# A change to a kernel

A Trainium2 kernel in Tile. Each change is traced through the code before it is run; then its result is given, and at the end why.

## The inputs

From the reference program:

~~~python
D_MODEL = 2048
BATCH = 1
SEQ = 256
DEPTH = 1
D_MIX = D_MODEL
ATTN_WIDTH = D_MIX // 2
SSM_WIDTH = D_MIX - ATTN_WIDTH
DIFF_HEAD_DIM = 64
N_DIFF_HEADS = ATTN_WIDTH // (2 * DIFF_HEAD_DIM)
SSM_GROUP = 16
N_SSM_GROUPS = SSM_WIDTH // SSM_GROUP
SSM_STATE = 64
D_FF = ((8 * D_MODEL) // 3 + 255) // 256 * 256
Q_BLOCK = 128
DT_MIN = 1e-3
DT_MAX = 1e-1
LN_EPS = 1e-5
RMS_EPS = 1e-5
DEEPNORM_ALPHA = (2 * DEPTH) ** 0.25
DEEPNORM_BETA = (8 * DEPTH) ** -0.25
FFN_RES_WEIGHT = 0.5
N_SUBLAYERS = 3
IN_COLS = 3 * ATTN_WIDTH + SSM_WIDTH
kernel_name = 'hymba_style_diffattn_s5_macaron_deepnorm_adaln'
~~~

The reference program's inputs, by name, type and shape:

~~~text
x: float32 [1, 256, 2048]
c: float32 [1, 2048]
w_cond: float32 [1, 2048, 18432]
b_cond: float32 [1, 18432]
ffn1_w1: float32 [1, 2048, 5632]
ffn1_w3: float32 [1, 2048, 5632]
ffn1_w2: float32 [1, 5632, 2048]
w_in: float32 [1, 2048, 4096]
lambda_q1: float32 [1, 64]
lambda_k1: float32 [1, 64]
lambda_q2: float32 [1, 64]
lambda_k2: float32 [1, 64]
subln_g: float32 [1, 128]
ssm_a_re: float32 [1, 64, 64]
ssm_a_im: float32 [1, 64, 64]
ssm_log_dt: float32 [1, 64]
ssm_b_re: float32 [1, 64, 64, 16]
ssm_b_im: float32 [1, 64, 64, 16]
ssm_c_re: float32 [1, 64, 16, 64]
ssm_c_im: float32 [1, 64, 16, 64]
ssm_d: float32 [1, 1024]
glu_w: float32 [1, 1024, 1024]
glu_b: float32 [1, 1024]
w_out: float32 [1, 2048, 2048]
ffn2_w1: float32 [1, 2048, 5632]
ffn2_w3: float32 [1, 2048, 5632]
ffn2_w2: float32 [1, 5632, 2048]
ln_g: float32 [1, 3, 2048]
ln_b: float32 [1, 3, 2048]
~~~

## The kernel

This version passes the check below. Parts that the changes do not touch are left out, as marked.

~~~python
import math
from contextlib import ExitStack
import numpy as np
import concourse.bass as bass
import concourse.tile as tile
from concourse import mybir
from concourse.masks import make_identity
F32 = mybir.dt.float32
F32R = mybir.dt.float32r
I32 = mybir.dt.int32
AF = mybir.ActivationFunctionType
ALU = mybir.AluOpType
AX = mybir.AxisListType
D = 2048
T = 256
F = 5632
NK = D // 128
# ... lines 18 to 24 left out
NSLAB = 12
GVB = 4
CH = 1024
DL = 2
RAW = 4
AHEAD = 4
# ... lines 31 to 39 stand in the diff
Z_AT = (226, 231)
MAGIC = 12582912.0
NEG = -1.0e30
class Later:
    def __init__(self, engine):
        self.engine, self.ops = engine, []
    def __getattr__(self, name):
        def call(out, *a, **k):
# ... lines 48 to 50 left out
            self.ops.append((0.07 + n / 960.0, lambda: getattr(self.engine, name)(out, *a, **k)))
# ... lines 52 to 55 left out
class Job:
    def __init__(self, mm, src, post=None, hold=False):
        self.mm, self.src, self.hold = mm, src, hold
        self.pre, self.post = [], [post] if post else []
def tile_layer(tc, A, out):
    nc = tc.nc
    V, S, PE, SP, GP = nc.vector, nc.scalar, nc.tensor, nc.sync, nc.gpsimd
    with ExitStack() as ctx:
        sb = ctx.enter_context(tc.tile_pool(name="sb", bufs=1))
# ... lines 65 to 67 left out
        dram = ctx.enter_context(tc.tile_pool(name="dram", bufs=1, space=bass.MemoryType.DRAM))
# ... lines 69 to 72 left out
        def slab(name, dt=F32):
            return sb.tile([128, D], dt, tag="slab", name=name, bufs=NSLAB)
# ... lines 75 to 80 left out
        def cells(t):
            n = [0]
            def take(name=None, w=NG, dt=F32):
                n[0] += 1
                v = t[:, (n[0] - 1) * NG:(n[0] - 1) * NG + w]
                return v.bitcast(dt) if dt != F32 else v
# ... lines 87 to 93 stand in the diff
        for c0 in (0, 256):
            GP.affine_select(out=mask[:, c0:c0 + 128], in_=mask[:, c0:c0 + 128], compare_op=ALU.is_ge, fill=NEG,
                             base=0, pattern=[[-1, 128]], channel_multiplier=1)
        shapes = dict(cT=(NK,), bcT=(9, NK), lngT=(3, NK), lnbT=(3, NK), s5a=(3, NG), s5d=(8,), glub=(8,), sublng=(1,))
        sizes = {k: int(np.prod(v)) for k, v in shapes.items()}
        cst = sb.tile([128, sum(sizes.values())], F32, tag="cst", name="cst")
# ... lines 100 to 108 left out
        sc = sb.tile([128, NK], F32, tag="sc", name="sc")
        S.activation(sc, cT, AF.Silu)
        lam = sb.tile([128, 1], F32, tag="lam", name="lam")
        growD = dram.tile([3, D], F32, tag="growD", name="growD")
        scrA = dram.tile([8, 128, 1536], F32, tag="scrA", name="scrA")
        scrB = dram.tile([8, 128, D], F32, tag="scrB", name="scrB")
        KD = dram.tile([8, 128, 128], F32, tag="KD", name="KD")
        sD = dram.tile([1024, 4, 64], F32, tag="sD", name="sD")
        yD = dram.tile([1024, 4, 64], F32, tag="yD", name="yD")
        st = {"gv_rate": 0.0, "s5_rate": 0.0, "gv_credit": 0.0, "s5_credit": 0.0}
# ... lines 119 to 121 left out
        GS = {b: small([128, NK], f"gs{b}", 1) for b in (0, 3, 6)}
        BT = {b: small([128, NK], f"bt{b}", 1) for b in (0, 3, 6)}
# ... lines 124 to 136 left out
        def gv_step():
# ... lines 138 to 140 left out
            t = gv_tiles.pop(n)
# ... lines 142 to 148 left out
            if kt == NK - 1:
                gv_end(u, st.pop("acc"))
        def gv_end(u, a):
            kind, blk, i = u
            if kind == "p":
                ks = slice(4 * i, 4 * i + 4)
                P = {}
# ... lines 156 to 162 stand in the diff
                                           op0=ALU.add, op1=ALU.add)
                    if blk == 0:
                        V.tensor_tensor(bt, p[:, 0:4], bcT[:, blk, ks], op=ALU.add)
                    else:
# ... lines 167 to 171 left out
                    st["ready", blk, i] = True
                    if ("xT", blk, i) in st:
                        modulate(blk, i)
                stream.later(DL, total)
                stream.later(DL + 1, finish)
                return
            sub = blk // 3
# ... lines 179 to 185 stand in the diff
                                  start=False, stop=j == 3, skip_group_check=True)
                    g = w2([1, 512], "grow")
                    V.tensor_scalar(g, p, 1.0, 1.0 if sub == 1 else 0.5, op0=ALU.add, op1=ALU.mult)
                    GP.dma_start(growD[sub:sub + 1, q * 512:(q + 1) * 512], g)
                    if q == 3:
                        st["ready", blk] = True
                return go
            stream.later(DL, gate(2 * i))
            stream.later(DL + 1, gate(2 * i + 1))
        def modulate(blk, q):
            x = st.pop(("xT", blk, q))
            for k in range(4 * q, 4 * q + 4):
                put(kx(st["U"][0], k), kx(st["U"][1], k), x[:, (k % 4) * T:(k % 4 + 1) * T],
                    GS[blk][:, k:k + 1], BT[blk][:, k:k + 1], k % 2)
# ... lines 200 to 204 left out
        def drain():
# ... lines 206 to 211 left out
            while bg5 and st["s5_credit"] > 0.0:
                cost, f = bg5.pop(0)
                f()
                st["s5_credit"] -= cost
        def drain_s5():
            while bg5:
                bg5.pop(0)[1]()
# ... lines 219 to 225 left out
        def vexp(V, o, x, take, n=NG):
# ... lines 227 to 271 left out
        def cmul(V, ore, oim, ar, ai, br, bi, t1, t2, conj_im=False):
# ... lines 273 to 281 left out
        def s5_prep():
# ... lines 283 to 286 left out
            dt, mag, cs, sn, lr, li, kr, ki, u, v, r4, c4, s4, q1, q2, q3, q4 = (p2() for _ in range(17))
            W = {}
# ... lines 289 to 292 left out
            vsincos(E, sn, cs, u, p2)
            E.tensor_tensor(lr, mag, cs, op=ALU.mult)
# ... lines 295 to 310 left out
            cmul(E, q3, q4, cs, sn, cs, sn, q1, q2)
# ... lines 312 to 315 left out
            def begin():
                W["a"], W["b"], W["f"] = slab("s5w"), slab("s5w"), [pslab("s5f"), pslab("s5f")]
                W["X"] = [W["b"][:, 0:1024]] * 2
                W["est"] = W["b"][:, 1024:2048]
                GP.memset(W["b"][:, 0:1024], 0.0)
                for x in W["f"]:
                    GP.memset(x[:, 0:1280], 0.0)
                GP.dma_start(scrA[:, :, 1024:1536].rearrange("b p x -> p b x"),
                             W["b"][:, 0:512].unsqueeze(1).to_broadcast([128, 8, 512]))
                W["dI"] = W["f"][0][:, 1280:1536].rearrange("p (b x) -> p b x", b=8)
                for g in range(4):
                    sl = slice(32 * g, 32 * g + 32)
# ... lines 328 to 331 left out
            def quarter(q):
                def load():
                    GP.dma_start(W["f"][1][:, 1280:1792].rearrange("p (k x) -> p k x", k=4),
                                 A["s5bc"][:, :, q * 128:(q + 1) * 128])
                return load
            def quarter_ops(q):
                g0 = 8 * q
                def go():
                    B = [v3(W["f"][1][:, 1280:1792], i) for i in range(4)]
                    t = [v3(pool[:, 17 * NG:17 * NG + 384], i) for i in range(3)]
                    w = [[v3(W["a"], 4 * r + j) for j in range(4)] for r in range(2)]
                    c = [[v3(W["a"], 8 + 4 * r + j) for j in range(4)] for r in range(2)]
                    W["c0"] = (B[2], t[2])
                    lrb, lib = wide(lr, g0, 8, 16), wide(li, g0, 8, 16)
                    cmul(E, w[0][3], w[1][3], wide(kr, g0, 8, 16), wide(ki, g0, 8, 16), B[0], B[1], t[0], t[1])
                    E.tensor_scalar(t[2], B[3], -1.0, None, op0=ALU.mult)
                    for i in range(4):
                        if i < 3:
                            cmul(E, w[0][2 - i], w[1][2 - i], w[0][3 - i], w[1][3 - i], lrb, lib, t[0], t[1])
                        src = (B[2], t[2]) if i == 0 else (c[0][i - 1], c[1][i - 1])
                        cmul(E, c[0][i], c[1][i], src[0], src[1], lrb, lib, t[0], t[1], True)
                    bg5[0:0] = E.take()
                return go
            def pads(b):
                def go():
                    X = W["X"][b % 2].rearrange("p (r g j e h) -> p r g j e h", r=2, g=4, j=4, e=2)
                    Fv = W["f"][b % 2][:, 0:1280].rearrange("p (r g k e h) -> p r g k e h", r=2, g=4, k=5, e=2)
                    gs = slice(4 * (b % 2), 4 * (b % 2) + 4)
                    for e in range(2):
                        ps_ = slice(e * 64, e * 64 + 64)
                        for r in range(2):
                            src = W["a"][ps_, r * 512:(r + 1) * 512].rearrange("p (j g h) -> p g j h", j=4, h=16)
                            S.copy(X[ps_, r, :, :, e, :], src[:, gs])
                            src = W["a"][ps_, 1024 + r * 512:1024 + (r + 1) * 512].rearrange("p (j g h) -> p g j h",
                                                                                            j=4, h=16)
                            S.copy(Fv[ps_, r, :, 1:5, e, :], src[:, gs])
                            S.copy(Fv[ps_, r, :, 0, e, :], W["c0"][r][ps_, gs, :])
                return go
            def mats(b):
                def go():
                    X, Fb, est = W["X"][b % 2], W["f"][b % 2], W["est"]
                    for r in range(2):
                        p = psum()
                        for g in range(4):
# ... lines 376 to 383 stand in the diff
                            PE.matmul(pk[32 * g:32 * g + 32, 0:128],
                                      X[:, (r * 4 + g) * 128 + 96:(r * 4 + g) * 128 + 128],
                                      Fb[:, (r * 4 + g) * 160:(r * 4 + g) * 160 + 128],
                                      start=r == 0, stop=r == 1, tile_position=(0, 32 * g))
                    ks = small([128, 128], "ks", 2)
                    S.copy(ks, pk[:, 0:128])
                    GP.tensor_tensor(ks[:, 0:32], ks[:, 0:32], W["dI"][:, b, :], op=ALU.add)
                    GP.dma_start(KD[b], ks)
                    for j in range(4):
                        n = 128 - 32 * j
                        GP.dma_start(
                            scrA[b, 32 * j:32 * j + 32, 1024:1536].rearrange("p (g x) -> p g x", g=4)[:, :, 32 * j:128],
                            KD[b].rearrange("(g p) x -> p g x", g=4)[:, :, 0:n])
                return go
            def tables(hf):
                g0 = 16 * hf
                def go():
                    if hf == 0:
                        for k in ("a", "b", "f", "X", "est", "dI", "c0"):
                            W.pop(k)
                        W["cs"], W["rt"] = slab("tabc"), slab("tabr")
                    x = W["cs"].rearrange("p (r g c) -> p r g c", r=2, c=64)
                    R3 = W["rt"][:, 0:1024].rearrange("p (g c) -> p g c", c=64)
                    E.memset(x[:, 0, :, 0:1], 1.0)
                    E.memset(x[:, 1, :, 0:1], 0.0)
                    E.tensor_copy(R3, wide(r4, g0, 16, 64))
                    E.memset(R3[:, :, 0:1], 0.0)
                    E.tensor_copy(q1, c4)
                    E.tensor_copy(q2, s4)
                    for n in (1, 2, 4, 8, 16, 32):
                        t = [W["rt"][:, 1024 + i * 512:1024 + i * 512 + 16 * n].rearrange("p (g c) -> p g c", c=n)
                             for i in range(2)]
                        cmul(E, x[:, 0, :, n:2 * n], x[:, 1, :, n:2 * n], x[:, 0, :, 0:n], x[:, 1, :, 0:n],
                             wide(q1, g0, 16, n), wide(q2, g0, 16, n), t[0], t[1])
                        if n < 32:
                            cmul(E, q3, q4, q1, q2, q1, q2, u, v)
                            E.tensor_copy(q1, q3)
                            E.tensor_copy(q2, q4)
                    def store():
                        d = scrB[4 * hf:4 * hf + 4, :, 1280:2048].rearrange("b p (r x) -> p b r x", r=3)
                        for r in range(3):
                            src = W["cs"][:, r * 1024:(r + 1) * 1024] if r < 2 else W["rt"][:, 0:1024]
                            GP.dma_start(d[:, :, r, :], src.rearrange("p (b x) -> p b x", b=4))
                        if hf == 1:
                            W.clear()
                    bg5[0:0] = E.take() + [(0.1, store)]
                return go
# ... lines 431 to 449 left out
        class Stream:
            def __init__(self):
                self.jobs, self.q, self.raws, self.parts = [], [], {}, {}
# ... lines 453 to 455 left out
            def later(self, n, f):
                self.due.setdefault(self.done + n, []).append(f)
            def add(self, jobs):
                self.q += jobs
# ... lines 460 to 466 left out
            def split_to(self, k):
                while self.sp < min(k, len(self.q), self.limit):
                    self.load_to(self.sp + 1)
                    raw = self.raws.pop(self.sp)
                    hi = ring.tile([128, CH], F32R, tag="hi", name="hi", bufs=AHEAD)
                    lo = ring.tile([128, CH], F32R, tag="lo", name="lo", bufs=AHEAD)
                    S.copy(hi, raw)
# ... lines 474 to 477 left out
            def run(self, n):
                for _ in range(n):
                    j = self.q[self.done]
                    for f in j.pre:
                        f()
                    j.mm(*self.parts.pop(self.done))
                    for f in j.post:
                        f()
                    for f in self.due.pop(self.done, []):
                        f()
                    self.done += 1
                    if not j.hold:
                        self.split_to(self.done + AHEAD)
                        drain()
            def flush(self):
                while self.due:
                    for f in self.due.pop(min(self.due)):
                        f()
        stream = Stream()
        def pairs(name):
            return [slab(name + "h", F32R) for _ in range(2)], [slab(name + "l", F32R) for _ in range(2)]
        def kx(tiles, k, t0=0, t1=T):
            return tiles[k // 8][:, (k % 8) * T + t0:(k % 8) * T + t1]
        def put(hi, lo, src, scale, bias, on_act=0):
            f = w1([128, T], "uf")
            S.activation(f, src, AF.Identity, scale=scale, bias=bias)
            if on_act:
                S.copy(hi, f)
            else:
                V.tensor_copy(hi, f)
            V.tensor_tensor(lo, f, hi.bitcast(F32), op=ALU.subtract)
        def form_a(p, hi, lo, UH, UL, k0, first, last):
            for k in range(8):
                w = hi[:, k * 128:(k + 1) * 128]
                PE.matmul(p, w, kx(UH, k0 + k), start=first and k == 0, stop=False)
                PE.matmul(p, w, kx(UL, k0 + k), start=False, stop=False)
            for k in range(8):
                PE.matmul(p, lo[:, k * 128:(k + 1) * 128], kx(UH, k0 + k), start=False, stop=last and k == 7)
        def form_b1(p, hi, lo, AH, AL, k0, t, first, last):
            ts = slice(t * 128, t * 128 + 128)
            for i in range(2):
                w = hi[:, i * 512:(i + 1) * 512]
                PE.matmul(p, kx(AH, k0 + i, ts.start, ts.stop), w, start=first and i == 0, stop=False)
                PE.matmul(p, kx(AL, k0 + i, ts.start, ts.stop), w, start=False, stop=False)
            for i in range(2):
                PE.matmul(p, kx(AH, k0 + i, ts.start, ts.stop), lo[:, i * 512:(i + 1) * 512],
# ... lines 524 to 556 left out
        def residual(t, db, p):
            cs = slice(db * 512, (db + 1) * 512)
# ... lines 559 to 563 left out
        def ln_token(sub, t):
# ... lines 565 to 567 left out
            ve, rs = small([128, 1], "ve"), small([128, 1], "rs")
            V.tensor_scalar(ve, mv[:, 1:2], EPS, None, op0=ALU.add)
            rsqrt(rs, ve, 1, "ln")
            if sub == 2:
                gb, bb = st["gb"]
                for q in range(2):
                    cs = slice(q * 1024, (q + 1) * 1024)
# ... lines 575 to 580 left out
            for q in range(4):
                cs = slice(q * 512, (q + 1) * 512)
# ... lines 583 to 594 left out
        def affine(t, q, last):
            def go():
                gb, bb = st["gb"]
                cs = slice(q * 1024, (q + 1) * 1024)
                Y = st["X"][t][:, cs]
                V.tensor_tensor(Y, Y, gb[:, cs], op=ALU.mult)
                def add():
                    V.tensor_tensor(Y, Y, bb[:, cs], op=ALU.add)
                    if last:
                        st.pop("gb")
                stream.later(1, add)
# ... lines 606 to 608 left out
        def ffn(w13, w2, blk):
            jobs = []
            B = {}
            def mk_ko(q, f):
# ... lines 613 to 615 left out
                def mm(hi, lo):
                    if first:
                        B["ko", f] = psum()
                    for m in range(2):
                        p = B["ko", f][:, m * 256:(m + 1) * 256]
                        for k in range(4):
                            w = hi[:, m * 512 + k * 128:m * 512 + (k + 1) * 128]
                            PE.matmul(p, w, kx(st["U"][0], 4 * q + k), start=first and k == 0 and m == 0, stop=False,
                                      skip_group_check=True)
                            PE.matmul(p, w, kx(st["U"][1], 4 * q + k), start=False, stop=False, skip_group_check=True)
                    for m in range(2):
                        p = B["ko", f][:, m * 256:(m + 1) * 256]
                        for k in range(4):
                            PE.matmul(p, lo[:, m * 512 + k * 128:m * 512 + (k + 1) * 128], kx(st["U"][0], 4 * q + k),
                                      start=False, stop=last and k == 3, skip_group_check=True)
                def post():
                    if keep:
                        if q == 3:
                            up_post(B.pop(("ko", f)), f)
                        return
                    p = B.pop(("ko", f))
                    n = f - 1 - f // 4
                    if q == 0 and n % 4 == 0:
                        B["sum", n // 4] = slab("kosum") if n // 4 == 2 else pslab("kosum")
                    a = B["sum", n // 4][:, n % 4 * 512:(n % 4 + 1) * 512]
                    if q == 0:
                        S.copy(a, p)
                    else:
                        V.tensor_tensor(a, p, a, op=ALU.add)
                    if q == 3:
                        stream.later(1, lambda: up_post(a, f))
                        if f == 15:
                            for i in range(3):
                                B.pop(("sum", i))
                return Job(mm, w13[f, :, :, q * 512:(q + 1) * 512].rearrange("m p x -> p m x"), post)
            def up_post(p, slot):
                if slot == 0:
                    st["H"] = pairs("H")
                s, h = w1([128, T], "sg"), w1([128, T], "h")
                hh, hl = kx(st["H"][0], slot), kx(st["H"][1], slot)
                S.activation(s, p[:, 0:256], AF.Silu)
                def mul():
                    V.tensor_tensor(h, s, p[:, 256:512], op=ALU.mult)
                    stream.later(1, hi)
                def hi():
                    S.copy(hh, h)
# ... lines 662 to 664 left out
                stream.later(1, mul)
            def mk_up(ft, m, h, slot):
                def mm(hi, lo):
                    if m == 0 and h == 0:
                        B["ps"] = psum()
                    form_a(B["ps"][:, m * 256:(m + 1) * 256], hi, lo, *st["U"], 8 * h, h == 0, h == 1)
                def post():
                    up_post(B["ps"], slot)
                return Job(mm, halves(w13[ft, m], h), post if m and h else None)
            def mk_down(pi, db, c, nch, f):
# ... lines 675 to 678 left out
                def post():
                    cs = slice(db * 512, (db + 1) * 512)
                    if pi == 0 and db == 0:
                        st["Y"] = [slab("Y"), slab("Y")]
                    for t in range(2):
                        p, y = B["pd"][t], st["Y"][t][:, cs]
                        if pi == 0:
                            S.copy(y, p)
# ... lines 687 to 695 left out
                return Job(mm, src, post if c == nch - 1 else None)
            def load_gate():
                gv_until("ready", blk + 2)
                st["G"] = pslab("G")
                GP.dma_start(st["G"], growD[blk // 3:blk // 3 + 1, :].to_broadcast([128, D]))
            def z(t):
                def go():
                    Y, X = st["Y"][t], st["X"][t]
                    V.tensor_tensor(Y, Y, st["G"], op=ALU.mult)
                    stream.later(1, lambda: V.scalar_tensor_tensor(out=Y, in0=X, scalar=ALPHA, in1=Y,
                                                                   op0=ALU.mult, op1=ALU.add))
                    if t == 1:
                        st.pop("X")
                return go
            tail = last_block(B, lambda: st["H"], 3, blk // 3)
            for q in range(4):
                for f in range(16):
                    jobs.append(mk_ko(q, f))
                jobs[16 * q].pre.append(lambda q=q: gv_until("ready", blk, q))
            for pi, (f0, nf) in enumerate(PIECES):
                for s in range(16 if pi == 0 else 0, nf):
                    for m in range(2):
                        for h in range(2):
                            jobs.append(mk_up(f0 + s, m, h, s))
                for db in range(4):
                    for c in range(nf // 2):
                        jobs.append(mk_down(pi, db, c, nf // 2, f0 + 2 * c))
            jobs[LOAD_X].post.append(load_gate)
            for t in range(2):
                jobs[Z_AT[t]].post.append(z(t))
            return jobs
        def mixer():
            jobs = []
            M = {}
            def chain(*fs):
                def go(i=0):
                    fs[i]()
                    if i + 1 < len(fs):
                        stream.later(1, lambda: go(i + 1))
                return go
            def mk_s(t, hf):
                def mm(hi, lo):
                    if hf == 0 and t % 2 == 0:
                        M["ps", t // 2] = psum()
                    M["pt"] = p = M["ps", t // 2][:, (t % 2) * T:(t % 2 + 1) * T]
                    for k in range(8):
                        w = hi[:, k * 128:(k + 1) * 128]
                        PE.matmul(p, w, kx(st["U"][0], 8 * hf + k), start=hf == 0 and k == 0 and t % 2 == 0,
                                  stop=False, skip_group_check=True)
                        PE.matmul(p, w, kx(st["U"][1], 8 * hf + k), start=False, stop=False, skip_group_check=True)
                    for k in range(8):
                        PE.matmul(p, lo[:, k * 128:(k + 1) * 128], kx(st["U"][0], 8 * hf + k), start=False,
                                  stop=hf == 1 and k == 7, skip_group_check=True)
                def post():
                    s = w1([128, 4, 64], "sT")
# ... lines 751 to 757 stand in the diff
                            M["U4"] = slab("U4")
                        for i in range(4):
                            GP.dma_start(
                                M["U4"][32 * i:32 * i + 32, h * 1024:(h + 1) * 1024]
                                .rearrange("p (g c) -> p g c", c=64),
                                sD[h * 512:(h + 1) * 512, i, :].rearrange("(g p) c -> p g c", p=32))
                return Job(mm, halves(A["win_a"][t], hf), post if hf else None)
            def mk_qk(h, which, hf):
                def mm(hi, lo):
                    if hf == 0:
                        M["ps"] = psum()
                    form_a(M["ps"][:, 0:256], hi, lo, *st["U"], 8 * hf, hf == 0, hf == 1)
                def post():
                    if h == 0:
                        M[which] = slab(which)
                    S.copy(M[which][:, h * T:(h + 1) * T], M["ps"][:, 0:256])
                return Job(mm, halves(A["win_a"][8 + 2 * h + (which == "k")], hf), post if hf else None)
            def mk_v(db, c):
                def mm(hi, lo):
                    if c == 0:
                        M["pd"] = [psum(), psum()]
                    form_b(M["pd"], hi, lo, *st["U"], c * 2, c == 0, c == 7)
                def post():
                    if db == 0:
                        M["v"] = slab("v")
                    for t in range(2):
                        S.copy(M["v"][:, t * 1024 + db * 512:t * 1024 + (db + 1) * 512], M["pd"][t])
                return Job(mm, halves(A["win_v"][db, c // 2], c % 2), post if c == 7 else None)
            def s5_load(b):
                def go():
                    e, m = slab("s5e"), st["ph"].tile([128, D], F32, tag="s5m", name="s5m")
                    GP.dma_start(e[:, 0:1536], scrA[b])
                    GP.dma_start(m, scrB[b])
                    M["b", b] = (e, m)
                return go
            def s5_batch(b):
                X = {}
                def enter():
                    X["e"], X["m"] = e, m = M.pop(("b", b))
                    X["p"] = p = psum()
                    for r in range(2):
                        for g in range(4):
                            PE.matmul(p[:, r * 256 + g * 64:r * 256 + (g + 1) * 64],
                                      e[:, r * 512 + g * 128:r * 512 + (g + 1) * 128],
                                      M["U4"][:, (4 * b + g) * 64:(4 * b + g + 1) * 64], start=True, stop=True)
                def rot():
# ... lines 804 to 806 left out
                    X["a"], X["c"] = a, c = w2([128, 2, 256], "sa"), w2([128, 2, 256], "sb")
                    pv = X.pop("p").rearrange("p (r x) -> p r x", r=2)
# ... lines 809 to 814 left out
                    for r in range(2):
                        V.tensor_tensor_scan(c[:, r, :], X["m"][:, 1792:2048], a[:, r, :], 0.0,
                                             op0=ALU.mult, op1=ALU.add)
                def back():
                    a, c, d = X.pop("a"), X.pop("c"), w2([128, 2, 256], "sd")
# ... lines 820 to 826 stand in the diff
                                    d[:, 0, :].rearrange("p (g c) -> p g c", c=64)[:, :, 0:63], op=ALU.add)
                def leave():
                    e, m, h = X["e"], X["m"], X["h"]
                    p = psum()
                    for g in range(4):
                        o = p[:, g * 64:(g + 1) * 64]
                        PE.matmul(o, e[:, 1024 + g * 128:1024 + (g + 1) * 128],
                                  M["U4"][:, (4 * b + g) * 64:(4 * b + g + 1) * 64], start=True, stop=False)
# ... lines 835 to 850 stand in the diff
                M["yt"] = st["ph"].tile([128, D], F32, tag="s5m", name="yt")
                for t in range(8):
                    GP.dma_start(M["yt"][:, t * T:(t + 1) * T], yD[t * 128:(t + 1) * 128].rearrange("p i c -> p (i c)"))
            def gelu(ts):
                def go():
                    for t in ts:
                        S.activation(M["g"][:, t * T:(t + 1) * T].rearrange("p (c i) -> p i c", i=4),
                                     M["yt"][:, t * T:(t + 1) * T].rearrange("p (i c) -> p i c", i=4),
                                     AF.Gelu_apprx_tanh)
# ... lines 860 to 868 stand in the diff
                    V.tensor_tensor(M["gl"][0][:, cs], M["g"][:, cs], M["gh"][0][:, cs].bitcast(F32), op=ALU.subtract)
                return go
            def head(h):
                X = {}
                parts = (slice(0, 128), slice(128, 384))
                def scores():
                    q, k = M["q"], M["k"]
                    X["p"] = []
                    for c in range(2):
                        p = psum()
                        rows = slice(64 * c, 64 * c + 64)
                        PE.matmul(p[:, 0:128], q[rows, h * T:h * T + 128], k[rows, h * T:h * T + 128],
                                  start=True, stop=True)
                        PE.matmul(p[:, 128:384], q[rows, h * T + 128:h * T + 256], k[rows, h * T:(h + 1) * T],
                                  start=True, stop=True)
                        X["p"].append(p)
                def top():
                    X["pr"] = pr = st["ph"].tile([128, 2, 384], F32, tag="pr", name="pr")
                    mx = small([128, 2, 2], "mx")
                    for c, p in enumerate(X.pop("p")):
# ... lines 889 to 893 left out
                def exps():
                    pr, nb = X["pr"], X["nb"]
                    X["sm"] = sm = small([128, 2, 2], "sm")
                    for c in range(2):
                        for t, cs in enumerate(parts):
                            S.activation(pr[:, c, cs], pr[:, c, cs], AF.Exp, scale=0.125, bias=nb[:, c, t:t + 1],
                                         accum_out=sm[:, c, t:t + 1])
                def norm():
# ... lines 902 to 906 left out
                    for t, cs in enumerate(parts):
                        S.mul(pr[:, 1, cs], pr[:, 1, cs], nl[:, t:t + 1])
                def diff():
                    pr, ri = X["pr"], X["ri"]
                    for t, cs in enumerate(parts):
                        V.scalar_tensor_tensor(out=pr[:, 0, cs], in0=pr[:, 0, cs], scalar=ri[:, 0, t:t + 1],
                                               in1=pr[:, 1, cs], op0=ALU.mult, op1=ALU.add)
                def w_turn():
                    pr = X["pr"]
                    p = psum()
                    for i in range(3):
                        PE.transpose(p[:, i * 128:(i + 1) * 128], pr[:, 0, i * 128:(i + 1) * 128], ident)
                    S.copy(M["q"][:, h * T:(h + 1) * T], p[:, 0:256])
                    S.copy(M["k"][:, h * T:h * T + 128], p[:, 256:384])
                def av():
                    w = [M["q"][:, h * T:h * T + 128], M["q"][:, h * T + 128:(h + 1) * T], M["k"][:, h * T:h * T + 128]]
                    v = [M["v"][:, t * 1024 + h * 128:t * 1024 + (h + 1) * 128] for t in range(2)]
                    p = psum()
                    PE.matmul(p[:, 0:128], w[0], v[0], start=True, stop=True)
                    PE.matmul(p[:, 128:256], w[1], v[0], start=True, stop=False)
                    PE.matmul(p[:, 128:256], w[2], v[1], start=False, stop=True)
                    if h == 0:
                        M["ssq"] = small([128, 16], "ssq", 1)
                    for t in range(2):
# ... lines 931 to 951 stand in the diff
                    for h2 in range(h0, h1, 2):
                        p = psum()
                        for i in range(4):
                            h, t = h2 + i // 2, i % 2
                            PE.transpose(p[:, i * 128:(i + 1) * 128],
                                         M["v"][:, t * 1024 + h * 128:t * 1024 + (h + 1) * 128], ident)
                        for i in range(2):
                            put(kx(M["AH"], h2 + i), kx(M["AL"], h2 + i), p[:, i * 256:(i + 1) * 256], g08, 0.0, i)
                    if h1 == NH:
                        M.pop("v")
                return go
            def mk_glu(j):
                def mm(hi, lo):
                    M["ps"] = psum()
                    form_a(M["ps"][:, 0:256], hi, lo, M["gh"], M["gl"], 0, True, True)
                def post():
                    s, h = w1([128, T], "sg"), w1([128, T], "h")
                    if j == 0:
                        M["AH"], M["AL"] = pairs("A")
                    hh, hl = kx(M["AH"], 8 + j), kx(M["AL"], 8 + j)
                    S.activation(s, M["ps"][:, 0:256], AF.Sigmoid, bias=glub[:, j:j + 1])
                    def mul():
                        V.tensor_tensor(h, s, M["g"][:, j * T:(j + 1) * T], op=ALU.mult)
                        S.copy(hh, h)
                        if j == 7:
                            M.pop("g"), M.pop("gh"), M.pop("gl")
                    stream.later(1, mul)
                    stream.later(2, lambda: V.tensor_tensor(hl, h, hh.bitcast(F32), op=ALU.subtract))
                return Job(mm, halves(A["gluw"][j // 2], j % 2), post)
# ... lines 981 to 983 left out
            def mk_o(db, i):
# ... lines 985 to 989 left out
                def post():
# ... lines 991 to 995 left out
                return Job(mm, src, post if i == 7 else None)
            def load_gate():
                gv_until("ready", 5)
                st["G"] = slab("G")
                GP.dma_start(st["G"], growD[1:2, :].to_broadcast([128, D]))
                st["Y"] = st.pop("X")
                for t in range(2):
                    S.mul(st["Y"][t], st["Y"][t], ALPHA)
            def start_U():
                st.pop("U")
            g08 = small([128, 1], "g08", 1)
            V.tensor_scalar(g08, sublng, 1.0 - LAMBDA_INIT, None, op0=ALU.mult)
            jobs += [mk_s(t, hf) for hf in range(2) for t in range(8)]
            jobs += [mk_v(db, c) for db in range(2) for c in range(8)]
            for h in range(NH):
                jobs += [mk_qk(h, w, hf) for w in "qk" for hf in range(2)]
            jobs += [mk_glu(j) for j in range(8)]
            jobs += [mk_o(db, c) for db in range(4) for c in range(8)]
            for b in range(8):
                if b < 2:
                    jobs[8 + b].pre.append(s5_load(b))
# ... lines 1017 to 1029 stand in the diff
        lam_prep()
        parts = [ffn(A["f1w13"], A["f1w2"], 0), mixer(), ffn(A["f2w13"], A["f2w2"], 6)]
        for p in parts:
            stream.add(p)
        st["U"] = pairs("U")
        xT = [slab("xT"), slab("xT")]
        def load_xT(q):
            st["xT", 0, q] = x = xT[q // 2][:, (q % 2) * 1024:(q % 2 + 1) * 1024]
            SP.dma_start(x.rearrange("p (k t) -> p k t", t=T), A["xT"][:, 4 * q:4 * q + 4, :])
# ... lines 1039 to 1046 left out
        stream.limit = 0
        steps(NK)
        stream.limit = 10 ** 6
# ... lines 1050 to 1053 left out
        for i in range(64):
            n = 18 + (i + 1) * 14 // 12 if i < 12 else 32 + i - 11
            n = min(n, 64)
            stream.q[i].post.append(lambda n=n: steps(n - gv_n["done"]))
        stream.run(48)
        xT.clear()
        stream.run(16)
# ... lines 1061 to 1063 left out
        def load_x():
            st["X"] = [slab("X"), slab("X")]
            for t in range(2):
                SP.dma_start(st["X"][t], A["x"][t * 128:(t + 1) * 128, :])
        stream.q[LOAD_X].post.insert(0, load_x)
        st["gv_rate"], st["s5_rate"] = R_F1[:2]
        stream.q[LOAD_X].post.insert(0, lambda: (drain_s5(), st.update(gv_rate=R_F1[2])))
        stream.run(len(parts[0]) - 64)
        stream.flush()
        gv_until("ready", 3, 3)
# ... lines 1074 to 1076 left out
        st["U"] = pairs("U")
        def modulated(k2):
            p = turn(k2)
            for k in (2 * k2, 2 * k2 + 1):
                put(kx(st["U"][0], k), kx(st["U"][1], k), p[:, (k % 2) * T:(k % 2 + 1) * T],
                    GS[3][:, k:k + 1], BT[3][:, k:k + 1], k % 2)
        for k2 in range(4):
            modulated(k2)
        for i in range(2):
            stream.later(i, lambda i=i: [modulated(4 + 2 * i + j) for j in range(2)])
# ... lines 1087 to 1095 stand in the diff
        st["X"] = st["Y"]
        load_affine(1)
        st["U"] = pairs("U")
        xT = [slab("xT"), slab("xT")]
        def kept(k2):
# ... lines 1101 to 1106 stand in the diff
                if ("ready", 6, q) in st:
                    modulate(6, q)
        for k2 in range(2):
            kept(k2)
# ... lines 1111 to 1114 left out
        st["gv_rate"] = R_F2[0]
        stream.run(48)
        xT.clear()
        stream.run(16)
        st["gv_rate"] = R_F2[1]
        stream.run(len(parts[2]) - 64 - 24)
        load_affine(2)
        stream.run(24)
        stream.flush()
def layout(inp):
# ... lines 1125 to 1128 left out
    o["xT"] = x.T.reshape(NK, 128, T).transpose(1, 0, 2)
    o["cT"] = a["c"][0].reshape(NK, 128).T
# ... lines 1131 to 1151 left out
    o["glub"] = a["glu_b"][0].reshape(8, 128).T
    o["sublng"] = a["subln_g"][0].reshape(128, 1)
    o["lamv"] = np.stack([a[f"lambda_{n}"][0] for n in ("q1", "k1", "q2", "k2")])
# ... lines 1155 to 1161 left out
    o["s5d"] = a["ssm_d"][0].reshape(8, 128).T
    o["cst"] = np.concatenate([o.pop(k).reshape(128, -1) for k in ("cT", "bcT", "lngT", "lnbT", "s5a", "s5d", "glub",
                                                                   "sublng")], 1)
    return {k: np.ascontiguousarray(v) for k, v in o.items()}
def kernel(**inputs):
# ... lines 1167 to 1172 left out
    out = nc.dram_tensor("out_0_dram", (T, D), F32, kind="ExternalOutput").ap()
# ... lines 1174 to 1176 left out
    return r.results[0]["out_0_dram"].reshape(1, T, D)
~~~

## The check

Each version is built for the chip and then run in the instruction-level simulator with its race detector on. The run must end, and the outputs must be finite and agree with the reference within bounds. A version can fail by a data race, a semaphore race, a deadlock, NaN or inf, wrong values, a read of memory that it has not written, or a refusal by the build. The simulator fills memory that was never written with NaN and refuses most reads of bytes that still belong to an earlier tile. Tile gives a tile its slot at its first write; tiles of one tag take their slots in the order in which the code first writes them, while other ready work may be reordered; a deadlock over slots is found when the kernel is built.

## Change 1, to the kernel above

~~~diff
--- before.py
+++ after.py
@@ -31,9 +31,10 @@
 KOP = (0, 4, 8, 12)
 UNITS = ([("p", 0, q) for q in range(4)] + [("g", 2, h) for h in range(2)] + [("p", 3, q) for q in range(4)]
          + [("g", 5, h) for h in range(2)] + [("p", 6, q) for q in range(4)] + [("g", 8, h) for h in range(2)])
-R_F1 = (0.5, 0.8, 0.5)
-R_MX = (0.6, 0.3)
-R_F2 = (0.9, 0.6)
+R_F1 = (0.5, 0.95, 0.5)
+R_MX = (0.45, 0.9)
+R_F2 = (0.85, 0.6)
+R_SW = 72
 S5_AT = 20
 S5_STEP = 4
 LOAD_X = 222
@@ -87,7 +88,7 @@
             return take
         ident = sb.tile([128, 128], F32, tag="ident", name="ident")
         make_identity(nc, ident)
-        ones = sb.tile([128, 128], F32, tag="ones", name="ones")
+        ones = sb.tile([128, 1], F32, tag="ones", name="ones")
         V.memset(ones, 1.0)
         mask = sb.tile([128, 384], F32, tag="mask", name="mask")
         GP.memset(mask, 0.0)
@@ -156,7 +157,7 @@
                 def total():
                     P["p"] = psum()
                     for j in range(8):
-                        PE.matmul(P["p"][:, j:j + 1], a[:, j * 128:(j + 1) * 128], ones[:, 0:1], start=True, stop=True)
+                        PE.matmul(P["p"][:, j:j + 1], a[:, j * 128:(j + 1) * 128], ones, start=True, stop=True)
                 def finish():
                     p, gs, bt = P.pop("p"), GS[blk][:, ks], BT[blk][:, ks]
                     V.scalar_tensor_tensor(out=gs, in0=p[:, 4:8], scalar=1.0, in1=bcT[:, blk + 1, ks],
@@ -179,7 +180,7 @@
             def gate(q):
                 def go():
                     p = psum()[0:1, :]
-                    PE.matmul(p, ones[:, 0:1], a[:, (q % 2) * 512:(q % 2 + 1) * 512], start=True, stop=False,
+                    PE.matmul(p, ones, a[:, (q % 2) * 512:(q % 2 + 1) * 512], start=True, stop=False,
                               skip_group_check=True)
                     for j in range(4):
                         PE.matmul(p[:, j * 128:(j + 1) * 128], bcT[:, blk, 4 * q + j:4 * q + j + 1], ident,
@@ -376,8 +377,8 @@
                             PE.transpose(p[:, g * 128:(g + 1) * 128], X[:, (r * 4 + g) * 128:(r * 4 + g + 1) * 128],
                                          ident)
                         S.copy(est[:, r * 512:(r + 1) * 512], p)
-                    GP.dma_start(scrA[b, :, 0:1024], est)
-                    GP.dma_start(scrB[b, :, 0:1280], Fb[:, 0:1280])
+                    S.dma_start(scrA[b, :, 0:1024], est)
+                    S.dma_start(scrB[b, :, 0:1280], Fb[:, 0:1280])
                     pk = psum()
                     for g in range(4):
                         for r in range(2):
@@ -751,7 +752,7 @@
                     S.copy(s, M["pt"].rearrange("p (c i) -> p i c", i=4))
                     if t % 2:
                         M.pop(("ps", t // 2))
-                    GP.dma_start(sD[t * 128:(t + 1) * 128], s)
+                    S.dma_start(sD[t * 128:(t + 1) * 128], s)
                     if t % 4 == 3:
                         h = t // 4
                         if h == 0:
@@ -820,7 +821,7 @@
                     V.tensor_tensor(a, c, X["bc"], op=ALU.mult)
                     V.tensor_tensor(d, c, X["bs"], op=ALU.mult)
                     X["h"] = h = X["e"][:, 1536:2048].rearrange("p (r g c) -> p r g c", r=2, g=4)
-                    GP.memset(h[:, :, :, 0:1], 0.0)
+                    V.memset(h[:, :, :, 0:1], 0.0)
                     V.tensor_tensor(h[:, 0, :, 1:64], a[:, 0, :].rearrange("p (g c) -> p g c", c=64)[:, :, 0:63],
                                     d[:, 1, :].rearrange("p (g c) -> p g c", c=64)[:, :, 0:63], op=ALU.subtract)
                     V.tensor_tensor(h[:, 1, :, 1:64], a[:, 1, :].rearrange("p (g c) -> p g c", c=64)[:, :, 0:63],
@@ -835,16 +836,16 @@
                         for r in range(2):
                             PE.matmul(o, m[:, r * 640 + g * 160 + 32:r * 640 + (g + 1) * 160],
                                       h[:, r, g, 0:64], start=False, stop=r == 1)
+                    if b < 6:
+                        s5_load(b + 2)()
                     y = w1([128, 4, 64], "y4")
                     S.copy(y, p[:, 0:256].rearrange("p (g c) -> p g c", c=64))
                     for i in range(4):
-                        GP.dma_start(yD[b * 128:(b + 1) * 128, i, :].rearrange("(g p) c -> p g c", p=32),
+                        S.dma_start(yD[b * 128:(b + 1) * 128, i, :].rearrange("(g p) c -> p g c", p=32),
                                      y[32 * i:32 * i + 32])
                     X.clear()
                     if b == 7:
                         M.pop("U4")
-                    if b < 6:
-                        s5_load(b + 2)()
                 return chain(enter, rot, scan, back, leave)
             def load_y():
                 M["g"] = st["ph"].tile([128, D], F32, tag="s5m", name="g")
@@ -860,9 +861,13 @@
                     if ts[-1] == 7:
                         M.pop("yt")
                 return go
-            def g_hi():
-                M["gh"], M["gl"] = [slab("gh", F32R)], [slab("gl", F32R)]
-                S.copy(M["gh"][0], M["g"])
+            def g_hi(i):
+                def go():
+                    if i == 0:
+                        M["gh"], M["gl"] = [slab("gh", F32R)], [slab("gl", F32R)]
+                    cs = slice(i * 1024, (i + 1) * 1024)
+                    S.copy(M["gh"][0][:, cs], M["g"][:, cs])
+                return go
             def g_lo(i):
                 def go():
                     cs = slice(i * 1024, (i + 1) * 1024)
@@ -931,21 +936,27 @@
                         jk = w1([128, 128], "jk")
                         S.activation(jk, p[:, t * 128:(t + 1) * 128], AF.Square,
                                      accum_out=M["ssq"][:, 2 * h + t:2 * h + t + 1])
-                        S.copy(v[t], p[:, t * 128:(t + 1) * 128])
+                    V.tensor_copy(M["v"].rearrange("p (t x) -> p t x", t=2)[:, :, h * 128:(h + 1) * 128],
+                                  p[:, 0:256].rearrange("p (t x) -> p t x", t=2))
                     X.clear()
                     if h == NH - 1:
                         M.pop("q"), M.pop("k")
                 return chain(scores, top, exps, norm, diff, w_turn, av)
-            def o_norm(h0, h1):
+            def o_scale(h0, h1):
                 def go():
                     n = 2 * (h1 - h0)
                     ve, rs = small([128, n], "ove"), small([128, n], "ors")
                     V.tensor_scalar(ve, M["ssq"][:, 2 * h0:2 * h1], 1.0 / 128.0, EPS, op0=ALU.mult, op1=ALU.add)
                     rsqrt(rs, ve, n, "o")
+                    M["rs", h0] = rs
+                return go
+            def o_norm(h0, h1):
+                def go():
+                    rs = M.pop(("rs", h0))
                     for h in range(h0, h1):
                         for t in range(2):
                             o = M["v"][:, t * 1024 + h * 128:t * 1024 + (h + 1) * 128]
-                            S.mul(o, o, rs[:, 2 * (h - h0) + t:2 * (h - h0) + t + 1])
+                            V.tensor_scalar(o, o, rs[:, 2 * (h - h0) + t:2 * (h - h0) + t + 1], None, op0=ALU.mult)
                 return go
             def o_turn(h0, h1):
                 def go():
@@ -1017,13 +1028,13 @@
                 jobs[S5_AT + S5_STEP * b].pre.append(s5_batch(b))
             e = S5_AT + S5_STEP * 7 + 5
             jobs[e].post.append(load_y)
-            jobs[e + 3].post.append(chain(gelu(range(4)), gelu(range(4, 8)), g_hi, g_lo(0), g_lo(1)))
+            jobs[e + 2].post.append(chain(*(gelu(range(2 * i, 2 * i + 2)) for i in range(4)), g_hi(0), g_lo(0), g_hi(1), g_lo(1)))
             for h in range(NH):
-                jobs[36 + 4 * h].pre.append(head(h))
+                jobs[37 + 4 * h].pre.append(head(h))
             jobs[64].post.append(start_U)
-            jobs[65].post.append(chain(o_norm(0, 4), o_turn(0, 4), o_norm(4, 6), o_turn(4, 6)))
-            jobs[71].post.append(chain(o_norm(6, 8), o_turn(6, 8)))
-            jobs[68].post.append(load_gate)
+            jobs[64].post.append(chain(o_scale(0, 6), o_norm(0, 6), o_turn(0, 2), o_turn(2, 4), o_turn(4, 6)))
+            jobs[72].post.append(chain(o_scale(6, 8), o_norm(6, 8), lambda: None, o_turn(6, 8)))
+            jobs[76].post.append(load_gate)
             return jobs
         open_phase("ph0")
         fill, rest = s5_prep()
@@ -1087,9 +1098,9 @@
         stream.later(2, affines)
         new_stats()
         st["gv_rate"] = R_MX[0]
-        stream.run(64)
+        stream.run(R_SW)
         st["gv_rate"] = R_MX[1]
-        stream.run(40)
+        stream.run(104 - R_SW)
         stream.flush()
         gv_until("ready", 6, 0)
         open_phase("ph2")
@@ -1101,6 +1112,12 @@
             p = turn(k2)
             q = k2 // 2
             x = xT[q // 2][:, (k2 % 4) * 512:(k2 % 4 + 1) * 512]
+            if ("ready", 6, q) in st:
+                for i in range(2):
+                    k = 2 * k2 + i
+                    put(kx(st["U"][0], k), kx(st["U"][1], k), p[:, i * T:(i + 1) * T],
+                        GS[6][:, k:k + 1], BT[6][:, k:k + 1], i)
+                return
             S.copy(x, p)
             if k2 % 2:
                 st["xT", 6, q] = xT[q // 2][:, (q % 2) * 1024:(q % 2 + 1) * 1024]
~~~

### Trace

1. The diff in order.
 - Rates: `R_F1[1]`, `R_MX`, `R_F2` change; `R_SW = 72` splits the mixer run.
 - `ones` shrinks to [128,1], with its two printed uses.
 - `mats`: the scrA and scrB stores move from GP to the ACT queue. The sD and yD stores do too.
 - `back`: the memset of `h[..., 0:1]` moves to V.
 - `leave`: `s5_load(b + 2)` moves before the y copy.
 - `g_hi` is split in halves; gelu is split in four, starting at `e + 2`.
 - `av`: one V copy replaces two S copies into slab `v`.
 - `o_norm` is split into `o_scale` and `o_norm`; `M["rs", h0]` is a new key.
 - Heads start at 37+4h; the o chains start at 64 and 72; `load_gate` is at 76.
 - `kept` gains a direct `put` from PSUM.

2. Job numbers. `mk_s` is 0-15, `mk_v` 16-31, `mk_qk` 32-63, `mk_glu` 64-71, `mk_o` 72-103. That gives 104 jobs, and `stream.run(R_SW)` plus `stream.run(104 - R_SW)` is 72+32 = 104. In `run`, `pre` comes first, then `mm`, `post`, and `due` of the same number. `R_F1[:2]` is gv_rate then s5_rate, so 0.95 is S5 work per job; `drain_s5` still finishes that list at LOAD_X. The list keeps its order, so only its pace changes.

3. `ones`. In `total` it is a moving operand [128,1]; in `gate` a stationary [128,1] giving `psum()[0:1, :]`. Both equal the former `ones[:, 0:1]`. A use in a left-out line, such as `lam_prep`, cannot be seen.

4. ACT-queue DMAs. All are fp32 to fp32, with no cast, accumulate or transpose, so they suit HWDGE by the Trainium skill's DMA page. Could a reader on GP overtake them? scrA, scrB, sD and yD are `dram.tile`s, so the reads in `s5_load`, the U4 load and `load_y` get tracked dependencies with waits. The DMA page warns that order of issue does not order DMAs, but these waits do not rest on it. The next `S.copy(est...)` waits on a DMA issued earlier on that queue, so there is no cycle. The yD stores have 32 partitions, 4x64 runs: few descriptors.

5. The memset on V. `h` is columns 1536:2048 of `e`, and the load fills only `e[:, 0:1536]`. Column 0 of each group is set by `V.memset(h[:, :, :, 0:1], 0.0)`, columns 1:64 by the two `tensor_tensor`. The matmuls read `h[:, r, g, 0:64]`; all bytes are covered.

6. The earlier `s5_load(b + 2)`. Does it claim a slab before `e(b)` can be freed? Every access to `e(b)`, `m(b)` and `h` is a matmul already emitted above. The lines now after it touch only `p`, `y` and yD. At the old place the locals `e, m, h` were also alive. At job 36, X 2, U 4, U4 1, v 1, q and k 2, s5e 2 makes 12 of `NSLAB = 12`; e(b+2) replaces e(b). The order of first slab writes is unchanged because `y4` is not a slab. The GP load waits on PE, and those matmuls need nothing later from GP.

7. Gelu. e = 20+28+5 = 53. `load_y` is in post 53, and leave(7) runs at due 52, so yD is written in the code before that. Gelu pairs run at 55, 56, 57, 58; `g_hi(0)` 59, `g_lo(0)` 60, `g_hi(1)` 61, `g_lo(1)` 62. `if ts[-1] == 7` fires on range(6,8). `gh, gl` are created at i == 0 and each half of `g_lo` follows its `g_hi`. `mk_glu(0)` reads them at 64.

8. Heads. Head h has its scores in pre 37+4h and av at due 43+4h. q and k of head h are stored by post 35+4h. Head 5's av is at 63, head 6's at 67, head 7's at 71. `o_scale(0,6)` in post 64 reads ssq columns 0:12, all written. `o_scale(6,8)` in post 72 reads 12:16, written by 71. The first `rs` is popped at 65, before the second use of its tag.

9. The av copy. `M["v"]` viewed as (t x), t=2 gives x=1024, and the slice is [128,2,128], matching p[:,0:256]. V reads one PSUM tensor. S squares of the same bank are serialized with it by Tile's bank tracking, so no bank conflict. The matmuls reading `v` precede the overwrite.

10. o_turn. AH is created in `mk_glu(0)`'s own post at 64, before the appended posts. Turns run at 66, 67, 68; the last chain is 72, 73, 74 (empty), 75, so heads 6 and 7 arrive after job 75's matmuls. Would an `mk_o` job read k = 6, 7 earlier? Lines 981-989 are left out. In natural order job 75 would read them, and that would be an unwritten read. The signature `mk_o(db, i)` against `mk_v(db, c)`, with a separate `src`, suggests a permuted chunk, but the printed lines do not settle it. If glu or other heads come first, due 75 is early enough for a chunk at 76 or later.

11. `load_gate` at 76. Slab G now comes after q, k (71) and v (75) are dropped, so pressure falls. At 65: X 2, q, k, v 3, gh and gl 2, A 4 = 11 with U gone. Its consumer is the `mk_o` post at i == 7, first at job 79; `st["Y"]` and `st["G"]` exist by then.

12. `kept`. Question: if ready flips between the even and odd k2 of one q, the even half sits in `x` and is never modulated. For q=0, `gv_until("ready", 6, 0)` precedes both calls. For q=1 onwards the scheduling lines 1111-1114 are left out; the sibling `modulated` calls run in pairs inside one lambda, between which no `finish` can run. If not ready, the old path stores `st["xT", 6, q]` and `finish` modulates it. In the direct branch, `put` indexes k = 2*k2+i and GS[6][:, k], the same columns as `modulate`. The first half of U gets its slots before xT, but U and xT overlap either way: X 2, U 4, xT 2 beside gb and bb, and the mixer's A and G are finished.

13. Weighing. Space, legality, slots and orders close on printed lines. The riskiest new access is `o_turn(6, 8)` at due 75 against the `mk_o` order, whose lines are unseen; next is the pairing in `kept`. The line nearest to closing the first is `return Job(mm, src, post if i == 7 else None)`, where i counts positions. No certain fault is found; the forecast is a pass, with an unwritten read as the likeliest failure.

Verdict before the run: it passes the check (chance of passing: 83 in 100).

### Result

The version passed the check.

## Why change 1 passed

A near version read memory that it had not written, or went out of bounds:

~~~text
RuntimeError: Attempt to read data for sbuf tensor ssq_10798 (id: 1411) accessed memory that's partially uninitialized
~~~

From that version to this one:

~~~diff
--- before.py
+++ after.py
@@ -1033,5 +1033,5 @@
                 jobs[37 + 4 * h].pre.append(head(h))
             jobs[64].post.append(start_U)
-            jobs[63].post.append(chain(o_scale(0, 6), o_norm(0, 6), o_turn(0, 2), o_turn(2, 4), o_turn(4, 6)))
+            jobs[64].post.append(chain(o_scale(0, 6), o_norm(0, 6), o_turn(0, 2), o_turn(2, 4), o_turn(4, 6)))
             jobs[72].post.append(chain(o_scale(6, 8), o_norm(6, 8), lambda: None, o_turn(6, 8)))
             jobs[76].post.append(load_gate)
~~~

One tight new place is the join between head 5 and the first o chain. Head h starts in `jobs[37 + 4 * h].pre`, so head 5 starts at 57. Its seven stages step by `stream.later(1, ...)`, so `av` falls in `due` of 63. `run` executes `j.post` before `self.due.pop(self.done, [])`. With `jobs[64].post.append(chain(o_scale(0, 6), ...` the read of `M["ssq"][:, 2 * h0:2 * h1]`, columns 0:12, is issued after the `accum_out` writes of columns 10 and 11.

The near version hangs the chain on `jobs[63].post`. There `o_scale` is emitted before `av` of head 5 in the same job. Columns 0:10 are written by then (head 4's `av` is due at 59), and 10:12 are not. The message names the ssq tensor and "partially uninitialized", which fits. It prints no columns or reader, so the pair comes from the code.

The second chain has the same margin: head 7's `av` is due at 71 and `o_scale(6, 8)` stands in post 72.

The rule comes from `run`'s order: Tile tracks dependencies in the order in which the code emits instructions, so a read emitted before its only write gets no wait for it. The check refuses the read as uninitialized.

On a chip. No chip run of this version is shown, and a pass in the simulator leaves that open.

The trace in hindsight. Step 8 decided it: `av` at 43+4h puts head 5 at 63, one job before post 64, so columns 0:12 are written. No step that the forecast rests on is false. Step 6's "Every access to `e(b)`, `m(b)` and `h` is a matmul" is too wide: `scan` reads `m` and `back` writes `h` on V. Those accesses are also emitted before the moved load, so its conclusion stands. Recounts hold: 104 jobs, e = 53, leave(7) at 52, 12 slabs at job 36, 11 at 65.

Step 10 left the `mk_o` order open because lines 981-989 are left out; the pass shows that in this program no read of AH or AL at k = 6, 7 comes before the turn at due 75. Step 11's consumer of `st["G"]` rests on left-out lines 991-995. Step 12's pairing of the `kept` calls was inferred from `modulated`, with lines 1111-1114 left out; the pass shows no half left unwritten in this build.

To carry over. When chains of deferred stages are moved between job slots, compute the slot of the producer's last stage and compare it with the consumer's slot; within one slot, check whether `post` or `due` runs first.
